# A change to a kernel

A Trainium2 kernel in raw Bass. Each change is traced through the code before it is run; then its result is given, and at the end why.

## The inputs

From the reference program:

~~~python
D_MODEL = 1024
BATCH = 1
SEQ = 256
DEPTH = 2
CTX_LEN = 256
GRID_W = 64
HEAD_DIM = 64
ROPE_THETA = 10000.0
EPS = 1e-6
NEG_INF = -1e30
D_FF = 2816
N_BRANCH = 4
BRANCH_W = 256
WA_Q_HEADS = 4
WA_KV_HEADS = 2
WA_WINDOW = 128
WA_BLOCK = 128
NA_HEADS = 4
NA_ROWS = 8
NA_COLS = 16
NA_QCOLS = 16
NA_KCOLS = 32
GA_Q_HEADS = 4
GA_KV_HEADS = 2
GA_BLOCK = 128
SSM_HEADS = 4
SSM_HEAD_DIM = 64
SSM_GROUPS = 2
SSM_STATE = 128
SSM_CONV = 5
SSM_CHUNK = 128
SSM_INNER = SSM_HEADS * SSM_HEAD_DIM
SSM_CONV_CH = SSM_INNER + 2 * SSM_GROUPS * SSM_STATE
IN_SIZES = (WA_Q_HEADS * HEAD_DIM, WA_KV_HEADS * HEAD_DIM, WA_KV_HEADS * HEAD_DIM,
            NA_HEADS * HEAD_DIM, NA_HEADS * HEAD_DIM, NA_HEADS * HEAD_DIM,
            GA_Q_HEADS * HEAD_DIM, GA_KV_HEADS * HEAD_DIM, GA_KV_HEADS * HEAD_DIM,
            SSM_INNER, SSM_CONV_CH, 2 * SSM_HEADS,
            N_BRANCH * D_MODEL)
kernel_name = 'hybrid_flow_backbone'
~~~

The reference program's inputs, by name, type and shape:

~~~text
x: float32 [1, 256, 1024]
c: float32 [1, 1024]
ctx: float32 [1, 256, 1024]
c_ctx: float32 [1024]
w_mod: float32 [2, 1024, 9216]
b_mod: float32 [2, 9216]
norm_ffn1: float32 [2, 1024]
ffn1_w_gate: float32 [2, 1024, 2816]
ffn1_w_up: float32 [2, 1024, 2816]
ffn1_w_down: float32 [2, 2816, 1024]
norm_mix: float32 [2, 1024]
w_in: float32 [2, 1024, 6920]
b_gate: float32 [2, 4096]
attn_sink: float32 [2, 4]
na_rpb: float32 [2, 4, 15, 31]
qk_norm_q: float32 [2, 64]
qk_norm_k: float32 [2, 64]
ssm_conv_w: float32 [2, 5, 768]
ssm_conv_b: float32 [2, 768]
ssm_dt_bias: float32 [2, 2, 4]
ssm_a_log: float32 [2, 2, 4]
ssm_d: float32 [2, 4]
ssm_norm: float32 [2, 256]
w_branch: float32 [2, 4, 256, 1024]
w_out: float32 [2, 1024, 1024]
norm_ffn2: float32 [2, 1024]
ffn2_w_gate: float32 [2, 1024, 2816]
ffn2_w_up: float32 [2, 1024, 2816]
ffn2_w_down: float32 [2, 2816, 1024]
final_norm: float32 [1024]
~~~

## The kernel

This version passes the check below. Parts that the changes do not touch are left out, as marked.

~~~python
from contextlib import ExitStack
import numpy as np
import concourse.bass as bass
from concourse import mybir
F32 = mybir.dt.float32
F32R = mybir.dt.float32r
ALU = mybir.AluOpType
ACT = mybir.ActivationFunctionType
AX_X = mybir.AxisListType.X
P = 128
LAYERS = 2
D = 1024
DC = D // P
LAT, CTX = 256, 256
TOK = LAT + CTX
FF = 2816
HD = 64
# ... lines 18 to 45 left out
CONST_COLS = {}
# ... lines 47 to 54 left out
def constants():
    c = np.zeros((P, CONSTS), np.float32)
    def put(name, a):
        lo, hi = CONST_COLS[name]
        c[:a.shape[0], lo:hi] = a
# ... lines 60 to 84 left out
    pos = np.arange(LAT)
    axes = np.stack([pos // GRID_W, pos % GRID_W], 0).astype(np.float32)
# ... lines 87 to 97 left out
class Signal:
    def __init__(self, nc, ctx, name, values, by=1):
        self.sem = ctx.enter_context(nc.semaphore(name))
        self.name, self.values, self.by, self.count = name, values, by, 0
    def done(self, ins, step=None):
# ... lines 103 to 107 left out
    def wait(self, eng, step):
        eng.wait_ge(self.sem, self.values.get((self.name, step), self.by))
class Unit:
    def __init__(self, kind, rows, dmas):
        self.kind, self.rows, self.dmas = kind, rows, dmas
SLOTS = 4
SLOT_ROWS = 10
PARTS = [(0, 8), (8, 8), (16, 6)]
# ... lines 116 to 119 left out
PORTIONS = {(0, "in"): (0, 2 * DC, (0,), ()), (0, "gate"): (2 * DC, 3 * DC, (), (0,)), (0, "rest"): (3 * DC, 9 * DC, (1, 2), (1, 2)),
            (1, "in"): (0, 3 * DC, (0,), (0,)), (1, "rest"): (3 * DC, 9 * DC, (1, 2), (1, 2))}
def plan_units():
    units, first = [], {}
    def stage(name, n, kind, rows, dmas=1):
        first[name] = len(units)
        units.extend(Unit(kind, rows, dmas) for _ in range(n))
    for l in range(LAYERS):
        if l == 0:
            stage("mod", MOD_FIRST, "mod", DC)
        for ffn in (1, 2):
            if ffn == 2:
                stage(("in", l), IN_CHUNKS, "product", DC)
                stage(("merge", l), 4 * DC, "product", DC + 2, 2)
                stage(("out", l), DC, "product", DC)
            for part, (_, n) in enumerate(PARTS):
                first["up", l, ffn, part] = len(units)
                for _ in range(2 * n):
                    if (l, ffn, part) in MOD_AT:
                        units.extend(Unit("mod", DC, 1) for _ in range(MOD_AT[l, ffn, part][2]))
                    units.append(Unit("product", DC, 1))
                stage(("down", l, ffn, part), DC, "product", n)
    count, products = [0] * SLOTS, 0
    for u, unit in enumerate(units):
        unit.slot = u % SLOTS
        count[unit.slot] += 16 * unit.dmas
        unit.loaded = count[unit.slot]
        unit.product = products
        products += unit.kind == "product"
    return units, first
def build(nc, values, x, c, ctx_tokens, c_ctx, w_mod, b_mod, norm_ffn1, ffn1_w_gate, ffn1_w_up, ffn1_w_down,
# ... lines 151 to 154 left out
    product_units = [u for u, unit in enumerate(units) if unit.kind == "product"]
    ffn_weights = {1: (ffn1_w_gate, ffn1_w_up, ffn1_w_down), 2: (ffn2_w_gate, ffn2_w_up, ffn2_w_down)}
    with ExitStack() as ctx:
        def sb(name, shape, dt=F32, where=ctx):
            return where.enter_context(nc.sbuf_tensor(name, shape, dt))
        def signal(name, by=1):
            return Signal(nc, ctx, name, values, by)
# ... lines 162 to 165 left out
        w_hi = [sb(f"w_hi{s}", [P, SLOT_ROWS, P], F32R) for s in range(2)]
        w_lo = [sb(f"w_lo{s}", [P, SLOT_ROWS, P], F32R) for s in range(2)]
# ... lines 168 to 192 left out
        tokf = sb("tokf", [P, 4, 8])
        tokb = sb("tokb", [P, 4, 8])
        nct = sb("nct", [P, 4, 8])
        tct = sb("tct", [P, 2, 8])
        tot = sb("tot", [P, 8])
        wdt_raw = sb("wdt_raw", [P, DC, 8])
        wdt_hi = sb("wdt_hi", [P, DC, 8], F32R)
        wdt_lo = sb("wdt_lo", [P, DC, 8], F32R)
        with ExitStack() as region:
            inner_hi = sb("inner_hi", [P, 8, TOK], F32R, region)
            inner_lo = sb("inner_lo", [P, 8, TOK], F32R, region)
        with ExitStack() as region:
            Q = sb("Q", [P, 8, TOK], F32, region)
            with ExitStack() as mixer:
                K = sb("K", [P, 14, TOK], F32, mixer)
                v_tok = sb("v_tok", [P, 4, 4 * P], F32, mixer)
                x_tok = sb("x_tok", [P, 4, 2 * P], F32, mixer)
                k_swap = sb("k_swap", [P, 2, TOK], F32, mixer)
            with ExitStack() as merge:
                y_hi = sb("y_hi", [P, 8, TOK], F32R, merge)
                y_lo = sb("y_lo", [P, 8, TOK], F32R, merge)
        with ExitStack() as region:
            x_in = sb("x_in", [P, 4, D], F32, region)
            pack1 = sb("pack1", [P, LAYERS, P], F32, region)
            cond_in = sb("cond_in", [2 * DC, P], F32, region)
            pack2 = sb("pack2", [PACK2, LAYERS, P], F32, region)
            out_rows = sb("out_rows", [P, 2, D], F32, region)
        bias_rows = nc.dram_tensor("bias_rows", (LAYERS, 4, 2 * ROWS - 1, GRID_W, P), F32, kind="Internal").ap()
        mod_rows = nc.dram_tensor("mod_rows", (LAYERS, 2, 4, MOD_CHUNKS * P), F32, kind="Internal").ap()
        bank = [ctx.enter_context(nc.psum_tensor(f"bank{b}", [P, TOK], F32)) for b in range(8)]
        def const(name):
            lo, hi = CONST_COLS[name]
            return cst[:, lo:hi]
        def chunk(c):
            return Q[:, QCHUNKS.index(c)] if c in QCHUNKS else K[:, KCHUNKS.index(c)]
        loaded = [ctx.enter_context(nc.semaphore(f"loaded{s}")) for s in range(SLOTS)]
# ... lines 229 to 234 stand in the diff
        inner_lo_made = ctx.enter_context(nc.semaphore("inner_lo_made"))
        added = ctx.enter_context(nc.semaphore("added"))
        gate_done = ctx.enter_context(nc.semaphore("gate_done"))
        gated = ctx.enter_context(nc.semaphore("gated"))
        branch_added = ctx.enter_context(nc.semaphore("branch_added"))
        mod_copied = ctx.enter_context(nc.semaphore("mod_copied"))
        mod_stored = ctx.enter_context(nc.semaphore("mod_stored"))
        mod_loads = signal("mod_loads", 16)
        mod_turned = signal("mod_turned")
        start_loads = signal("start_loads", 16)
        const_loads = signal("const_loads", 16)
        cond_loads = signal("cond_loads", 16)
        pack_loads = signal("pack_loads", 16)
        layer_loads = signal("layer_loads", 16)
        bias_loads = signal("bias_loads", 16)
        rows_written = signal("rows_written", 16)
        out_stored = signal("out_stored", 16)
        pe_start = signal("pe_start")
        start_copied = signal("start_copied")
        cond_ready = signal("cond_ready")
        vectors = signal("vectors")
        squares = signal("squares")
        sums = signal("sums")
        roots = signal("roots")
        normed = signal("normed")
        h_hi_made = signal("h_hi_made")
        h_made = signal("h_made")
        act_chain = signal("act_chain")
        dve_chain = signal("dve_chain")
        pool_chain = signal("pool_chain")
        projected = signal("projected")
        prep_done = signal("prep_done")
        prep_read = signal("prep_read")
        prepared = signal("prepared")
        act_read = signal("act_read")
        act_prepared = signal("act_prepared")
# ... lines 271 to 278 left out
        y_stored = signal("y_stored")
# ... lines 280 to 288 left out
        y_made = signal("y_made")
# ... lines 290 to 307 left out
        def first_part(last_layer, t):
            per = 1 if last_layer else 2
            return t // per if t % per == 0 else None
        def second_part(last_layer, t):
            per = 1 if last_layer else 2
            return t // per if t % per == per - 1 else None
# ... lines 314 to 330 left out
        block = ctx.enter_context(nc.Block())
        def tokens(l, name):
            return LAT if l == LAYERS - 1 and name in ("q", "merge", "ffn2") else TOK
        def in_tokens(l, c):
            return tokens(l, "q") if c in QCHUNKS or c >= SC_ else TOK
# ... lines 336 to 339 left out
        for l in range(LAYERS):
            for ffn in (1, 2):
                for part, (_, n) in enumerate(PARTS):
# ... lines 343 to 370 left out
        def _(sp):
            def columns(w, l, col, rows=None, row0=0):
                v = w[l].rearrange("(c p) n -> p c n", p=P)
                if rows is not None:
                    v = v[:, row0:row0 + rows, :]
                return v[:, :, bass.ds(col, P)]
            def load(u, i, per, *sources):
                unit = units[u]
                if u >= SLOTS or not isinstance(i, int):
                    old = units[u - SLOTS + per[0]]
                    if old.kind == "mod":
                        sp.wait_ge(unit_done, u - SLOTS + 1 + i * per[0])
                    else:
                        sp.wait_ge(lo_made, old.product - per[1] + 1 + i * per[1])
                for rows, src in sources:
                    sp.dma_start(raw[unit.slot][:, rows[0]:rows[1], :], src).then_inc(loaded[unit.slot], 16)
# ... lines 387 to 398 left out
            for l in range(LAYERS):
                if l == 0:
                    stage(first["mod"], MOD_FIRST, lambda j: [((0, DC), columns(w_mod, 0, j * P))])
                for ffn in (1, 2):
                    wg, wu, wd = ffn_weights[ffn]
                    if ffn == 2:
                        for pos, col in enumerate(IN_ORDER):
                            load(first["in", l] + pos, 0, (0, 0), ((0, DC), columns(w_in, l, col * P)))
                        u0 = first["merge", l]
                        def merge_unit(k, d, i):
                            load(u0 + k, i, (SLOTS, SLOTS) if not isinstance(i, int) else (0, 0),
                                 ((0, DC), columns(w_in, l, GATE_COL + k * D + d * P)),
                                 ((DC, DC + 2), w_branch[l, k].rearrange("(c p) n -> p c n", p=P)[:, :, bass.ds(d * P, P)]))
                        for k in range(4):
                            merge_unit(k, 0, 0)
                        with sp.Fori(1, DC) as d:
                            for k in range(4):
                                merge_unit(k, d, d)
                        stage(first["out", l], DC, lambda j: [((0, DC), columns(w_out, l, j * P))])
                    for part, (c0, n) in enumerate(PARTS):
                        u0 = first["up", l, ffn, part]
                        extra = MOD_AT.get((l, ffn, part))
                        ahead = extra[2] if extra else 0
                        step = 1 + ahead
                        def turn_loads(i, per):
                            for j in range(4):
                                for q in range(ahead):
                                    load(u0 + step * j + q, i, per, ((0, DC), columns(
                                        w_mod, extra[0], i * (4 * ahead * P) + (extra[1] + ahead * j + q) * P)))
                                load(u0 + step * j + step - 1, i, per,
                                     ((0, DC), columns((wg, wu)[j % 2], l, i * (2 * P) + (c0 + j // 2) * P)))
                        turn_loads(0, (0, 0))
                        with sp.Fori(1, n // 2) as i:
                            turn_loads(i, (4 * step, 4))
                        stage(first["down", l, ffn, part], DC, lambda j: [((0, n), columns(wd, l, j * P, n, c0))])
            for t in range(2):
                start_copied.wait(sp, ("out", t))
                out_stored.done(sp.dma_start(out[0, t * P:(t + 1) * P, :], out_rows[:, t, :]), t)
            out_stored.wait(sp, 1)
        def split_hi(act, n, i=0, per=(0, 0)):
            if n >= len(product_units):
                return
# ... lines 441 to 453 stand in the diff
            body(0)
            if n_turns > 2:
                with eng.Fori(1, n_turns - 1) as i:
                    body(i)
            if n_turns > 1:
                body(n_turns - 1)
        def at(u0, j, i, step=1):
            j = step * j + step - 1
            return (u0 + 4 * step * i + j, 0, (0, 0)) if isinstance(i, int) else (u0 + j, i, (4 * step, 4))
        def step_of(l, ffn, part):
            return 1 + MOD_AT[l, ffn, part][2] if (l, ffn, part) in MOD_AT else 1
        mod_first = {"start": 0}
        n_mod = MOD_FIRST // 4
        for key in sorted(MOD_AT):
            mod_first[key] = n_mod
            n_mod += PARTS[key[2]][1] // 2 * MOD_AT[key][2]
        mod_first["end"] = n_mod
        portion_fours = {(0, "in"): MOD_FIRST // 4, (0, "gate"): mod_first[0, 1, 1], (0, "rest"): mod_first[0, 2, 0],
# ... lines 472 to 490 stand in the diff
                for step in range(DC + 2):
                    for which, ((u, _, _), k) in enumerate(((a, step), (b, step - 2))):
                        if not 0 <= k < DC:
                            continue
                        if which == 0:
                            h_made.wait(pe, (*key, k))
# ... lines 497 to 503 stand in the diff
                            if which == 0 and between:
                                between()
            def h_rhs(n):
                return lambda k: (h_hi[:, k, 0:n], h_lo[:, k, 0:n])
            def sum_square(key, n, k):
                squares.wait(pe, (key, k))
                mm = pe.matmul(bank[6][:, 0:n], const("ones"), wa[:, k % 2, 0:n], start=(k == 0), stop=(k == DC - 1))
                sums.done(mm, (key, k))
            def modulation(u, i, per, j, m):
                unit = units[u]
                pe.wait_ge(loaded[unit.slot], unit.loaded + i * (16 * per[0] // SLOTS))
                if j == 0 and m is not None:
                    pe.wait_ge(mod_copied, m)
                for k in range(DC):
                    rows = slice(32 * (k % 4), 32 * (k % 4) + 32)
                    mm = pe.matmul(bank[7][rows, j * P:(j + 1) * P], cact[:, k, :], raw[unit.slot][:, k, :],
                                   start=(k < 4), stop=(k >= 4))
                mm.then_inc(unit_done, 1)
            def turn_modulation(l, portion):
                mod_loads.wait(pe, (l, portion))
                r0, r1, _, _ = PORTIONS[l, portion]
                n = r1 - r0
                pe.wait_ge(mod_copied, portion_fours[l, portion])
                for s in range(2):
                    for j in range(4):
                        mm = pe.matmul(bank[7][:, s * MOD_CHUNKS + r0:s * MOD_CHUNKS + r1], scores_flat[0:n, (4 * s + j) * P:(4 * s + j + 1) * P],
                                       const("ident")[0:n, 0:n], start=(j == 0), stop=(j == 3))
                mod_turned.done(mm, (l, portion))
            def up(l, ffn, part, n):
                u0, c0 = first["up", l, ffn, part], inner_first[l, ffn, part]
                step = step_of(l, ffn, part)
                if (ffn, part) == (1, 0):
                    vectors.wait(pe, (l, "in"))
                if (l, ffn, part) == (0, 1, 1):
                    vectors.wait(pe, (0, "gate"))
                def body(i):
                    start = 0
                    if part == 0 and isinstance(i, int) and i == 0:
                        m0 = mod_first.get((l, ffn, part))
                        if step == 2:
                            modulation(u0, 0, (0, 0), 0, m0)
                        for j in range(2):
                            pe.wait_ge(silu_done if j == 0 else inner_made, c0)
                        first_pair(at(u0, 0, 0, step), at(u0, 1, 0, step), n, (l, ffn),
                                   (lambda: modulation(u0 + 2, 0, (0, 0), 1, m0)) if step == 2 else None)
                        start = 2
                    for j in range(start, 4):
                        u, ii, per = at(u0, j, i, step)
                        for q in range(step - 1):
                            index = (step - 1) * j + q
                            modulation(u - (step - 1) + q, ii, per, index % 4, i * (step - 1) + (mod_first[l, ffn, part] + index // 4))
# ... lines 555 to 561 stand in the diff
                if key and d > 0:
                    sum_square(key, n, d - 1)
                for args in next_modulation(l, name, d):
                    turn_modulation(*args)
                if key and d == DC - 1:
                    sum_square(key, n, d)
            def down(l, ffn, part, n):
                u0, a0 = first["down", l, ffn, part], add_first[l, (ffn, part)]
                rows = PARTS[part][1]
                last = inner_first[l, ffn, part] + rows
# ... lines 572 to 579 stand in the diff
                    n = in_tokens(l, NORMED[i])
                    if i > 0:
                        act_read.wait(pe, (l, "qk", i - 1))
                    squares.wait(pe, (l, "qk", i))
                    mm = pe.matmul(bank[5][:, 0:n], const("blockones"), wa[:, i % 2, 0:n], start=True, stop=True)
                elif step == "rope":
                    c = ROTATED[i]
                    if i >= 2:
                        prep_read.wait(pe, (l, "rope", i - 2))
                    if c in NORMED:
                        prepared.wait(pe, (l, "qk", NORMED.index(c)))
                    else:
                        projected.wait(pe, (l, c))
                    mm = pe.matmul(bank[6 + i % 2][:, 0:LAT], const("rot"), chunk(c)[:, 0:LAT], start=True, stop=True)
                elif step == "swap":
                    c = SWAPPED[i]
                    prepared.wait(pe, (l, "rope", ROTATED.index(c)))
                    if c == CK:
                        act_read.wait(pe, (l, "qk", 2))
                    else:
                        prep_read.wait(pe, (l, "v", 3))
                    mm = pe.matmul(bank[5][:, :], const("swap"), chunk(c), start=True, stop=True)
                elif step == "v":
                    if i == 0:
                        act_prepared.wait(pe, (l, "swap", 1))
                    else:
                        prep_read.wait(pe, (l, "v", i - 1))
                    projected.wait(pe, (l, VCHUNKS[i]))
                    for t in range(4):
                        mm = pe.transpose(bank[5][:, t * P:(t + 1) * P], chunk(VCHUNKS[i])[:, t * P:(t + 1) * P], const("ident"))
                elif step == "dt":
                    prepared.wait(pe, (l, "wdt"))
                    for k in range(DC):
                        pe.matmul(bank[4][0:8, :], wdt_hi[:, k, :], h_hi[:, k, :], start=(k == 0), stop=False)
                        pe.matmul(bank[4][0:8, :], wdt_hi[:, k, :], h_lo[:, k, :], start=False, stop=False)
                        mm = pe.matmul(bank[4][0:8, :], wdt_lo[:, k, :], h_hi[:, k, :], start=False, stop=(k == DC - 1))
                elif step == "x":
# ... lines 617 to 651 left out
                start_loads.wait(pe, "all")
                for l in range(LAYERS):
                    pe.transpose(bank[0][:, l * P:(l + 1) * P], pack1[:, l, :], const("ident"))
                for l in range(LAYERS):
                    mm = pe.transpose(bank[0][:, 256 + l * PACK2:256 + (l + 1) * PACK2], pack2[:, l, :], const("ident")[0:PACK2, 0:PACK2])
                pe_start.done(mm, "packs")
            for l in range(LAYERS):
                last_layer = l == LAYERS - 1
                if l == 0:
                    cond_ready.wait(pe, "c")
                    cleared.wait(pe, "all")
                    for i in range(MOD_FIRST // 4):
                        for j in range(4):
                            modulation(*at(first["mod"], j, i), j, i or None)
                        if i == 1:
                            turn_packs()
                        for k in start_chunks(i):
                            if k == 0:
                                pack_loads.wait(pe, "all")
                            if k >= 3:
                                start_copied.wait(pe, ("x", k - 3))
                            for t in range(4):
                                mm = pe.transpose(bank[1 + k % 3][:, t * P:(t + 1) * P], x_in[:, t, k * P:(k + 1) * P], const("ident"))
                            pe_start.done(mm, ("x", k))
                            if k > 0:
                                sum_square((0, 1), TOK, k - 1)
                    sum_square((0, 1), TOK, DC - 1)
                    turn_modulation(0, "in")
                for part in range(len(PARTS)):
                    up(l, 1, part, TOK)
                    down(l, 1, part, TOK)
                u0 = first["in", l]
                for pos, c in enumerate(IN_ORDER):
                    if pos >= 4:
                        projected.wait(pe, (l, IN_ORDER[pos - 4]))
                    if pos == 0:
                        const_loads.wait(pe, "all")
# ... lines 689 to 695 stand in the diff
                n_tasks = len(tasks)
                n = tokens(l, "q")
                def mix(job):
                    br, h, st, _ = tasks[2 * job]
                    if job >= 1:
                        y_stored.wait(pe, (l, job - 1))
                    turned_copied.wait(pe, (l, 2 * job + 1))
                    row = HD * (h % 2)
                    v0 = value_column(br, h)
                    tiles = range(4) if st == 0 else range(2, 4)
                    for t in tiles:
                        mm = pe.matmul(bank[4][row:row + HD, 0:LAT], v_tok[:, t, v0:v0 + HD], turned_probs[job % 2][:, t, :],
                                       start=(t == tiles[0]), stop=(t == tiles[-1]))
                    mixed.done(mm, (l, job))
                def spread_sums(h, r):
                    if h > 0 or r > 0:
                        spread.wait(pe, (l, h - 1 + r, 1 - r))
                    mm = pe.matmul(bank[6][:, :], const("sel")[0:8, (4 * r + h) * P:(4 * r + h + 1) * P], dt_t[:, :],
                                   start=True, stop=True)
                    cum_spread.done(mm, (l, h, r))
                for t in range(n_tasks + 5):
                    head = spread_head(first_part(last_layer, t))
                    if t == 0:
                        projected.wait(pe, (l, IN_ORDER[-1]))
                        act_prepared.wait(pe, (l, "swap", 0))
                        prepared.wait(pe, (l, "cumtok", 0))
                    if head is not None:
                        spread_sums(head, 0)
                    if t < n_tasks:
                        br, h, st, qt = tasks[t]
                        if t >= 2:
                            exped.wait(pe, (l, t - 2))
                        row = HD * (h % 2)
                        q = chunk((AQ, BQ, CQ)[br] + h // 2)[row:row + HD, st * LAT + qt * P:st * LAT + (qt + 1) * P]
                        if br == 1:
                            k = chunk(BK + h // 2)
                        elif h // 2 == h % 2:
# ... lines 733 to 738 left out
                    if 2 <= t < n_tasks + 2:
# ... lines 740 to 745 left out
                        turned.done(mm, (l, s))
                    if t % 2 == 0 and 0 <= (t - 4) // 2 < n_tasks // 2:
                        mix((t - 4) // 2)
                    slot = second_part(last_layer, t)
                    head = spread_head(slot)
                    if head is not None:
                        spread_sums(head, 1)
                    found = source_step(behind(slot, 1))
                    if found:
                        step, h, s = found
                        nn = n if s >= 2 else LAT
                        if step > 0:
                            weighed.wait(pe, (l, step - 1))
                        g = h // 2
                        mm = pe.matmul(bank[5][:, 0:nn], chunk(SB_ + g)[:, s * P:(s + 1) * P], chunk(SC_ + g)[:, 0:nn], start=True, stop=True)
                        cb_done.done(mm, (l, step))
                    found = source_step(behind(slot, 2))
                    if found:
                        step, h, s = found
                        nn = n if s >= 2 else LAT
                        if step == 8:
                            ssm_read.wait(pe, (l, "y", 0))
                        weighed.wait(pe, (l, step))
                        row = HD * (h % 2)
                        mm = pe.matmul(bank[7][row:row + HD, 0:nn], x_tok[:, s, h * HD:(h + 1) * HD], weighed_by[step % 2][:, 0:nn],
                                       start=(step % 4 == 0), stop=(step % 4 == 3))
                        ssm_done.done(mm, (l, step))
                for g in range(2):
                    squares.wait(pe, (l, "ssm", g))
                    mm = pe.matmul(bank[6][:, 0:n], const("ones"), wa[:, g, 0:n], start=(g == 0), stop=(g == 1))
                prep_done.done(mm, (l, "ssm"))
                u0 = first["merge", l]
                g0 = l * 4 * DC
                turned_copied.wait(pe, (l, n_tasks - 1))
                def merge_turn(d):
                    straight = isinstance(d, int)
                    for k in range(4):
# ... lines 783 to 805 stand in the diff
                    up(l, 2, part, n)
                    down(l, 2, part, n)
            for t in range(2):
                for half in range(2):
                    for k in range(4 * half, 4 * half + 4):
                        if t == 0:
                            normed.wait(pe, ("final", k))
                        mm = pe.transpose(bank[2 * t + half][:, (k % 4) * P:(k % 4 + 1) * P], X[:, k, t * P:(t + 1) * P], const("ident"))
                    pe_start.done(mm, ("out", t, half))
        @block.scalar
        def _(act):
            def square(key, n, k):
                if k >= 2:
                    sums.wait(act, (key, k - 2))
                squares.done(act.activation(wa[:, k % 2, 0:n], X[:, k, 0:n], ACT.Square), (key, k))
            def root(key, psum_signal, step, psum, dst, scale):
                psum_signal.wait(act, step)
                roots.done(act.activation(dst, psum, ACT.Sqrt, bias=eps_col[0:psum.shape[0], 0:1], scale=scale), key)
            def norm_block(l, which, n, mod_i):
                root((l, which), sums, ((l, which), DC - 1), bank[6][:, 0:n], rstd[:, 0:n], 1.0 / D)
                vectors.wait(act, (l, "in" if mod_i == 0 else "rest"))
                for k in range(DC):
                    normed.wait(act, (l, which, k))
                    for st in streams(n):
                        cols = slice(st * LAT, (st + 1) * LAT)
                        ins = act.activation(h_hi[:, k, cols], wa[:, k % 2, cols], ACT.Identity,
                                             bias=mod[:, 3 * mod_i * DC + k, st:st + 1])
                    h_hi_made.done(ins, (l, which, k))
            def up(l, ffn, part, n):
                u0, c0 = first["up", l, ffn, part], inner_first[l, ffn, part]
                n0 = units[u0].product
                step = step_of(l, ffn, part)
                def body(i):
                    straight = isinstance(i, int)
                    for j in range(4):
                        _, ii, per = at(u0, j, i, step)
                        c = c0 + j // 2
# ... lines 843 to 845 left out
                        split_hi(act, n0 + j + 2 + (4 * i if straight else 0), ii, per)
                        if j % 2 == 0:
                            act.wait_ge(unit_done, u0 + step * (j + 1) + i * (4 * step))
                            if not (straight and c + 2 * i < 2):
                                act.wait_ge(inner_made, i * 2 + (c - 1))
                            act.activation(wa[:, (j // 2) % 2, 0:n], bank[j][:, 0:n], ACT.Silu).then_inc(silu_done, 1)
                        if j % 2 == 1:
                            act.wait_ge(inner_made, i * 2 + (c + 1))
                            act.activation(inner_hi[:, bass.ds(i * 2 + j // 2, 1), 0:n], wb[:, (j // 2) % 2:(j // 2) % 2 + 1, 0:n],
                                           ACT.Copy).then_inc(inner_hi_made, 1)
                turns(act, PARTS[part][1] // 2, body)
            def copy_modulation(done, m):
                act.wait_ge(unit_done, done)
# ... lines 859 to 861 left out
            def block_splits(l, name, u0):
                key, n = next_norm(l, name)
                for d in range(DC):
                    if key and d == 0:
                        act.activation(early_root[:, n_roots[key]:n_roots[key] + 1], eps_col[:, 0:1], ACT.Sqrt)
                    split_hi(act, units[u0].product + d + 2)
# ... lines 868 to 870 left out
            def prepare(l, step, i):
                if step == "square":
                    c = NORMED[i]
                    n = in_tokens(l, c)
# ... lines 875 to 878 left out
                elif step == "qk":
                    n = in_tokens(l, NORMED[i])
# ... lines 881 to 887 left out
                elif step == "conv" and i > 0 or step == "convend":
                    j = i if step == "convend" else i - 1
                    m = in_tokens(l, XS + j)
# ... lines 891 to 925 left out
            for l in range(LAYERS):
# ... lines 927 to 951 left out
                for pos, c in enumerate(IN_ORDER):
                    n = in_tokens(l, c)
                    split_hi(act, units[u0 + pos].product + 2)
                    act.wait_ge(unit_done, u0 + pos + 1)
                    src = bank[pos % 4][:, 0:n]
# ... lines 957 to 966 left out
                    for step, i in PREP.get(pos, ()):
# ... lines 968 to 970 left out
                n_tasks = len(tasks)
                def store_y(job):
                    br, h, st, _ = tasks[2 * job]
                    row = HD * (h % 2)
                    mixed.wait(act, (l, job))
                    y_stored.done(act.activation(chunk((AQ, BQ, CQ)[br] + h // 2)[row:row + HD, st * LAT:(st + 1) * LAT],
# ... lines 977 to 982 left out
                for t in range(n_tasks + 5):
# ... lines 984 to 997 left out
                    if t < n_tasks:
# ... lines 999 to 1008 left out
                    if 2 <= t < n_tasks + 2:
                        s = t - 2
                        _, _, st, qt = tasks[s]
# ... lines 1012 to 1017 left out
                    if t % 2 == 1 and 0 <= (t - 5) // 2 < n_tasks // 2:
# ... lines 1019 to 1033 left out
                for g in range(2):
                    skipped.wait(act, (l, g))
                    squares.done(act.activation(wa[:, g, 0:n], chunk(Z + g)[:, 0:n], ACT.Square), (l, "ssm", g))
                weighed.wait(act, (l, 15))
                y_stored.wait(act, (l, n_tasks // 2 - 1))
                for b, c in enumerate(QCHUNKS):
                    if b == 2:
                        root((l, "ssm"), prep_done, (l, "ssm"), bank[6][:, 0:n], rstd[:, 0:n], 1.0 / 256)
                    if c == Z:
                        ssm_out.wait(act, (l, 1))
                    y_hi_made.done(act.activation(y_hi[:, b, 0:n], chunk(c)[:, 0:n], ACT.Copy), (l, b))
                u0 = first["merge", l]
                n0, g0 = units[u0].product, l * 4 * DC
                def merge_turn(d):
                    straight = isinstance(d, int)
                    for k in range(4):
                        _, ii, per = at(u0, k, d)
                        split_hi(act, n0 + k + 2 + (4 * d if straight else 0), ii, per)
                        act.wait_ge(unit_done, u0 + k + 1 + d * 4)
                        if not (straight and d == 0 and k < 2):
# ... lines 1054 to 1057 left out
                for k in range(DC):
                    act.wait_ge(branch_added, 3 * (l * DC + k + 1))
                    if k == 0:
                        act.wait_ge(unit_done, first["out", l])
                    h_hi_made.done(act.activation(h_hi[:, k, 0:n], Q[:, k, 0:n], ACT.Copy), (l, "merged", k))
# ... lines 1063 to 1075 left out
        def _(dve):
            def link(ins):
                dve_link(dve, ins)
            def split_h(key, n, source, k):
                h_hi_made.wait(dve, (*key, k))
                h_made.done(dve.tensor_tensor(h_lo[:, k, 0:n], source, h_hi[:, k, 0:n].bitcast(F32), ALU.subtract), (*key, k))
            def norm_block(l, which, n, mod_i):
                key = (l, which)
                roots.wait(dve, key)
                link(dve.reciprocal(rstd[:, 0:n], rstd[:, 0:n]))
                for k in range(DC + 1):
                    if k < DC:
                        if k >= 2:
                            h_hi_made.wait(dve, (l, which, k - 2))
                            h_made.wait(dve, (l, which, k - 2))
# ... lines 1091 to 1095 left out
                    if k >= 1:
# ... lines 1097 to 1104 left out
                        h_made.done(ins, (l, which, j))
            def up(l, ffn, part, n):
                u0, c0 = first["up", l, ffn, part], inner_first[l, ffn, part]
                n0 = units[u0].product
                step = step_of(l, ffn, part)
                def body(i):
                    straight = isinstance(i, int)
                    for j in range(4):
                        _, ii, per = at(u0, j, i, step)
                        c = c0 + j // 2
                        b = (j // 2) % 2
                        split_lo(dve, n0 + j + 2 + (4 * i if straight else 0), ii, per)
                        if j % 2 == 1:
                            dve.wait_ge(unit_done, u0 + step * (j + 1) + i * (4 * step))
                            dve.wait_ge(silu_done, i * 2 + (c + 1))
                            if not (straight and c + 2 * i < 2):
                                dve.wait_ge(inner_lo_made, i * 2 + (c - 1))
                            dve.tensor_tensor(wb[:, b, 0:n], bank[j][:, 0:n], wa[:, b, 0:n], ALU.mult).then_inc(inner_made, 1)
                        if j % 2 == 1:
                            dve.wait_ge(inner_hi_made, i * 2 + (c + 1))
                            at_chunk = bass.ds(i * 2 + j // 2, 1)
                            dve.tensor_tensor(inner_lo[:, at_chunk, 0:n], wb[:, b:b + 1, 0:n],
                                              inner_hi[:, at_chunk, 0:n].bitcast(F32), ALU.subtract).then_inc(inner_lo_made, 1)
                turns(dve, PARTS[part][1] // 2, body)
            def add_block(l, name, u0, n, gate_i):
                for d in range(DC):
                    split_lo(dve, units[u0 + d].product + 2)
                    for args in next_modulation(l, name, d):
                        modulation_vectors(*args)
                    dve.wait_ge(unit_done, u0 + d + 1)
# ... lines 1135 to 1156 left out
            def prepare(l, step, i):
                if step in ("v", "rope", "x", "tok", "cum", "tot", "cumtok"):
                    prep_done.wait(dve, (l, step, i))
                if step == "conv":
                    nn = in_tokens(l, XS + i)
# ... lines 1162 to 1175 left out
                elif step == "qk":
                    c = NORMED[i]
                    n = in_tokens(l, c)
# ... lines 1179 to 1216 left out
            for l in range(LAYERS):
                for g in range(2):
                    for half in range(2):
                        rows = slice(half * HD, (half + 1) * HD)
                        head = 4 * l + 2 * g + half
                        ins = dve.tensor_copy(skip_w[rows, l, g:g + 1], skip_all[rows, head:head + 1])
            link(ins)
            for l in range(LAYERS):
# ... lines 1225 to 1242 left out
                for pos in range(IN_CHUNKS):
                    split_lo(dve, units[u0 + pos].product + 2)
                    for step, i in PREP.get(pos, ()):
# ... lines 1246 to 1250 left out
                n_tasks = len(tasks)
                for t in range(n_tasks + 5):
# ... lines 1253 to 1265 left out
                    if t < n_tasks:
# ... lines 1267 to 1279 left out
                    if 1 <= t <= n_tasks:
# ... lines 1281 to 1311 left out
                for b, c in enumerate(QCHUNKS):
                    if b == 2:
                        roots.wait(dve, (l, "ssm"))
# ... lines 1315 to 1320 left out
                    y_made.done(dve.tensor_tensor(y_lo[:, b, 0:nq], chunk(c)[:, 0:nq], y_hi[:, b, 0:nq].bitcast(F32), ALU.subtract), (l, b))
                y_made.wait(dve, (l, 7))
                u0 = first["merge", l]
                n0, g0 = units[u0].product, l * 4 * DC
                def merge_turn(d):
                    straight = isinstance(d, int)
                    for k in range(4):
                        _, ii, per = at(u0, k, d)
                        split_lo(dve, n0 + k + 2 + (4 * d if straight else 0), ii, per)
                        dve.wait_ge(unit_done, u0 + k + 1 + d * 4)
                        dve.wait_ge(gate_done, d * 4 + (g0 + k + 1))
                        merged = Q[:, bass.ds(d, 1), 0:nq]
# ... lines 1333 to 1335 left out
                        if k == 1 and not (straight and d == 0):
                            dve.wait_ge(branch_added, d * 3 + 3 * l * DC)
                        dve.tensor_tensor(merged if k == 0 else work, gate, branch, ALU.mult).then_inc(gated, 1)
                        if k > 0:
# ... lines 1340 to 1342 left out
                            dve.tensor_tensor(merged, merged, work, ALU.add).then_inc(branch_added, 1)
                turns(dve, DC, merge_turn)
                for k in range(DC):
                    split_h((l, "merged"), nq, Q[:, k, 0:nq], k)
# ... lines 1347 to 1352 left out
            roots.wait(dve, "final")
# ... lines 1354 to 1358 left out
        def _(pool):
# ... lines 1360 to 1367 left out
            def load_modulation(l, portion):
                pool.wait_ge(mod_stored, 32 * portion_fours[l, portion])
                r0, r1, _, _ = PORTIONS[l, portion]
                if portion != "in":
                    mod_turned.wait(pool, (l, "gate" if (l, portion) == (0, "rest") else "in"))
                elif l > 0:
                    y_made.wait(pool, (l - 1, 7))
                mod_loads.done(pool.dma_start(scores_flat[0:r1 - r0, :].rearrange("r (q c) -> r q c", c=P),
                                              mod_rows[l].rearrange("s j (r c) -> r (s j) c", c=P)[r0:r1]), (l, portion))
            def small_loads(l):
                if l > 0:
                    y_made.wait(pool, (l - 1, 7))
# ... lines 1380 to 1425 left out
_INS = ['x', 'c', 'ctx', 'c_ctx', 'w_mod', 'b_mod', 'norm_ffn1', 'ffn1_w_gate', 'ffn1_w_up', 'ffn1_w_down',
# ... lines 1427 to 1430 left out
def kernel(**inputs):
# ... lines 1432 to 1438 left out
    for _ in range(2):
# ... lines 1440 to 1446 left out
~~~

## The check

Each version is built for the chip and then run in the instruction-level simulator with its race detector on. The run must end, and the outputs must be finite and agree with the reference within bounds. A version can fail by a data race, a semaphore race, a deadlock, NaN or inf, wrong values, a read of memory that it has not written, or a refusal by the build. The simulator fills memory that was never written with NaN and refuses most reads of bytes that still belong to an earlier tile.

## Change 1, to the kernel above

~~~diff
--- before.py
+++ after.py
@@ -229,6 +229,7 @@
         unit_done = ctx.enter_context(nc.semaphore("unit_done"))
         hi_made = ctx.enter_context(nc.semaphore("hi_made"))
         lo_made = ctx.enter_context(nc.semaphore("lo_made"))
+        hi_used = ctx.enter_context(nc.semaphore("hi_used"))
         silu_done = ctx.enter_context(nc.semaphore("silu_done"))
         inner_made = ctx.enter_context(nc.semaphore("inner_made"))
         inner_hi_made = ctx.enter_context(nc.semaphore("inner_hi_made"))
@@ -441,13 +442,15 @@
             unit = units[product_units[n]]
             act.wait_ge(loaded[unit.slot], unit.loaded + i * (16 * unit.dmas * per[0] // SLOTS))
             if n >= 2:
-                act.wait_ge(unit_done, product_units[n - 2] + 1 + i * per[0])
+                act.wait_ge(hi_used, n - 1 + i * per[1])
             act.activation(w_hi[n % 2][:, 0:unit.rows, :], raw[unit.slot][:, 0:unit.rows, :], ACT.Copy).then_inc(hi_made, 1)
         def split_lo(dve, n, i=0, per=(0, 0)):
             if n >= len(product_units):
                 return
             unit = units[product_units[n]]
             dve.wait_ge(hi_made, n + 1 + i * per[1])
+            if n >= 2:
+                dve.wait_ge(unit_done, product_units[n - 2] + 1 + i * per[0])
             dve.tensor_tensor(w_lo[n % 2][:, 0:unit.rows, :], raw[unit.slot][:, 0:unit.rows, :],
                               w_hi[n % 2][:, 0:unit.rows, :].bitcast(F32), ALU.subtract).then_inc(lo_made, 1)
         def turns(eng, n_turns, body):
@@ -472,19 +475,23 @@
                          (1, "in"): mod_first[1, 1, 0], (1, "rest"): mod_first["end"]}
         @block.tensor
         def _(pe):
-            def product(u, i, per, psum, rows, rhs, before=None, row0=0, signal_it=True):
+            def product(u, i, per, *terms):
                 unit = units[u]
+                s = unit.product % 2
+                pe.wait_ge(hi_made, unit.product + 1 + i * per[1])
+                for psum, row0, rows, rhs, before in terms:
+                    for k in range(rows):
+                        if before:
+                            before(k)
+                        hi, lo = rhs(k)
+                        pe.matmul(psum, w_hi[s][:, row0 + k, :], hi, start=(k == 0), stop=False)
+                        mm = pe.matmul(psum, w_hi[s][:, row0 + k, :], lo, start=False, stop=False)
+                mm.then_inc(hi_used, 1)
                 pe.wait_ge(lo_made, unit.product + 1 + i * per[1])
-                s = unit.product % 2
-                for k in range(rows):
-                    if before:
-                        before(k)
-                    hi, lo = rhs(k)
-                    pe.matmul(psum, w_hi[s][:, row0 + k, :], hi, start=(k == 0), stop=False)
-                    pe.matmul(psum, w_hi[s][:, row0 + k, :], lo, start=False, stop=False)
-                    mm = pe.matmul(psum, w_lo[s][:, row0 + k, :], hi, start=False, stop=(k == rows - 1))
-                if signal_it:
-                    mm.then_inc(unit_done, 1)
+                for psum, row0, rows, rhs, _ in terms:
+                    for k in range(rows):
+                        mm = pe.matmul(psum, w_lo[s][:, row0 + k, :], rhs(k)[0], start=False, stop=(k == rows - 1))
+                mm.then_inc(unit_done, 1)
             def first_pair(a, b, n, key, between=None):
                 for u, i, per in (a, b):
                     pe.wait_ge(lo_made, units[u].product + 1 + i * per[1])
@@ -497,7 +504,9 @@
                         s = units[u].product % 2
                         psum, hi, lo = bank[which][:, 0:n], h_hi[:, k, 0:n], h_lo[:, k, 0:n]
                         pe.matmul(psum, w_hi[s][:, k, :], hi, start=(k == 0), stop=False)
-                        pe.matmul(psum, w_hi[s][:, k, :], lo, start=False, stop=False)
+                        mm = pe.matmul(psum, w_hi[s][:, k, :], lo, start=False, stop=False)
+                        if k == DC - 1:
+                            mm.then_inc(hi_used, 1)
                         mm = pe.matmul(psum, w_lo[s][:, k, :], hi, start=False, stop=(k == DC - 1))
                         if k == DC - 1:
                             mm.then_inc(unit_done, 1)
@@ -555,7 +564,7 @@
                         if not (isinstance(i, int) and i == 0):
                             read = silu_done if j % 2 == 0 else inner_made
                             pe.wait_ge(read, i * 2 + (c0 + j // 2 - 1))
-                        product(*at(u0, j, i, step), bank[j][:, 0:n], DC, h_rhs(n))
+                        product(*at(u0, j, i, step), (bank[j][:, 0:n], 0, DC, h_rhs(n), None))
                 turns(pe, PARTS[part][1] // 2, body)
             def between(l, name, d):
                 key, n = next_norm(l, name)
@@ -572,8 +581,8 @@
                 for d in range(DC):
                     if a0 + d >= 2:
                         pe.wait_ge(added, a0 + d - 1)
-                    product(u0 + d, 0, (0, 0), bank[4 + d % 2][:, 0:n], rows, lambda k: (inner_hi[:, k, 0:n], inner_lo[:, k, 0:n]),
-                            (lambda k: pe.wait_ge(inner_lo_made, last - rows + k + 1)) if d == 0 else None)
+                    product(u0 + d, 0, (0, 0), (bank[4 + d % 2][:, 0:n], 0, rows, lambda k: (inner_hi[:, k, 0:n], inner_lo[:, k, 0:n]),
+                                                (lambda k: pe.wait_ge(inner_lo_made, last - rows + k + 1)) if d == 0 else None))
                     between(l, (ffn, part), d)
             def prepare(l, step, i):
                 if step == "qk":
@@ -689,7 +698,7 @@
                         pe.wait_ge(inner_made, inner_first[l, 1, 2] + PARTS[2][1])
                         first_pair((u0, 0, (0, 0)), (u0 + 1, 0, (0, 0)), TOK, (l, "mix"))
                     if pos >= 2:
-                        product(u0 + pos, 0, (0, 0), bank[pos % 4][:, 0:in_tokens(l, c)], DC, h_rhs(in_tokens(l, c)))
+                        product(u0 + pos, 0, (0, 0), (bank[pos % 4][:, 0:in_tokens(l, c)], 0, DC, h_rhs(in_tokens(l, c)), None))
                     for step, i in PREP.get(pos, ()):
                         prepare(l, step, i)
                 tasks = attention_tasks(last_layer)
@@ -783,23 +792,23 @@
                         if not (straight and d == 0):
                             pe.wait_ge(gated, d * 4 + (g0 + k - 3))
                         u, ii, per = at(u0, k, d)
-                        product(u, ii, per, bank[k][:, 0:n], DC, h_rhs(n), signal_it=False)
-                        if straight and d == 0:
-                            y_made.wait(pe, (l, 2 * k + 1))
-                            if k == 0:
-                                y_stored.wait(pe, (l, n_tasks // 2 - 1))
-                            if k == 2:
-                                roots.wait(pe, (l, "ssm"))
-                        product(u, ii, per, bank[4 + k][:, 0:n], 2, lambda c: (y_hi[:, 2 * k + c, 0:n], y_lo[:, 2 * k + c, 0:n]),
-                                row0=DC)
+                        def before(c):
+                            if straight and d == 0:
+                                y_made.wait(pe, (l, 2 * k + c))
+                                if c == 0 and k == 0:
+                                    y_stored.wait(pe, (l, n_tasks // 2 - 1))
+                                if c == 0 and k == 2:
+                                    roots.wait(pe, (l, "ssm"))
+                        product(u, ii, per, (bank[k][:, 0:n], 0, DC, h_rhs(n), None),
+                                (bank[4 + k][:, 0:n], DC, 2, lambda c: (y_hi[:, 2 * k + c, 0:n], y_lo[:, 2 * k + c, 0:n]), before))
                 turns(pe, DC, merge_turn)
                 u0, a0 = first["out", l], add_first[l, "out"]
                 for d in range(DC):
                     pe.wait_ge(added, a0 + d - 1)
                     if d == 0:
                         pe.wait_ge(gated, g0 + 4 * DC)
-                    product(u0 + d, 0, (0, 0), bank[4 + d % 2][:, 0:n], DC, h_rhs(n),
-                            (lambda k: h_made.wait(pe, (l, "merged", k))) if d == 0 else None)
+                    product(u0 + d, 0, (0, 0), (bank[4 + d % 2][:, 0:n], 0, DC, h_rhs(n),
+                                                (lambda k: h_made.wait(pe, (l, "merged", k))) if d == 0 else None))
                     between(l, "out", d)
                 n = tokens(l, "ffn2")
                 for part in range(len(PARTS)):
~~~

### Trace

1. The hunks, in order.
 - A semaphore `hi_used` is added.
 - `split_hi` now waits on `hi_used >= n - 1 + i * per[1]` instead of on `unit_done`. `split_lo` takes over that `unit_done` wait. Buffers: `w_hi[2]`, `w_lo[2]`, `raw`.
 - `product` takes terms. All hi-weight matmuls come first, behind `hi_made`, with `hi_used` on the last. All `w_lo` matmuls follow, behind `lo_made`, with `unit_done` on the last.
 - `first_pair` increments `hi_used` on the second hi matmul of k = 7.
 - The calls in up, down, in and out are reshaped, with banks, row counts and `before` waits kept.
 - The merge joins two `product` calls into one with two terms, banks k and 4+k. Its y waits become a `before(c)`.

2. The count of `hi_used`. Each product increments it once, in `product` or in `first_pair`. Products 0..n-2 give n-1 increments, which is the wait value. For n = 2 the wait is 1, met by product 0. In a loop with four products per turn, `per[1]` is 4, so turn i adds 4i. In `first_pair`, a's increment comes at step 7 and b's at step 9, both on PE, so the order is a then b. Only TensorE increments it, and the Trainium skill states that matmuls complete in program order. The count closes.

3. PSUM groups. In a plain product, k = 0 starts the group, and the last `w_lo` matmul has `stop=(k == rows - 1)`. In the merge, two groups are open together, in bank k and bank 4+k, for example banks 0 and 4. The Trainium skill's PSUM page says that a first matmul clears the bits of its own 2 KiB bank only, so neither group loses its sum. Same bytes and operands as before, with only the order of the additions changed; values stay right if the data is right.

4. The merge waits. `before(c)` in turn 0 waits `y_made` 2k and then 2k+1, `y_stored` at k = 0 and `roots` at k = 2, all ahead of the first read of `y_hi` and `bank[4 + k]`. `before` runs only in the hi phase, and the lo phase follows on the same queue. Closed: the closure is called inside `product`, while k still has that value.

5. `w_lo`. The DVE write of `w_lo[n % 2]` must follow the lo matmuls of product n-2. The moved line `dve.wait_ge(unit_done, product_units[n - 2] + 1 + i * per[0])` says exactly that. PE reads `w_lo` behind `lo_made >= unit.product + 1`. Closed.

6. Can the moved wait deadlock? In the down block, DVE at step d runs `split_lo` for product d+2, waiting for product d; product d needs `lo_made` of d, done two steps before, and `added` of d-2. In up, step j waits for product j, whose lo part was made two steps earlier. Formerly `hi_made` of n already implied the same `unit_done`. No cycle appears.

7. `w_hi`, the buffer whose guard was weakened. It has two readers: PE (both hi matmuls) and DVE, in `w_hi[n % 2][:, 0:unit.rows, :].bitcast(F32)` of `split_lo`. The old guard, `unit_done` of n-2, implied `lo_made` of n-2, hence that the DVE read was over. `hi_used` of n-2 needs only `hi_made` of n-2, since PE waits for `lo_made` after `mm.then_inc(hi_used, 1)`. Question: does something else order `split_lo(n-2)` before `split_hi(n)`?

8. Up, local products 0, 1, 2, ... `first_pair` waits `lo_made` of both 0 and 1, so `split_hi` of 2 and 3 are covered. At j = 2 ACT writes product 4 over product 2's `w_hi[0]`. ACT at j = 1 has waited `inner_made >= c + 1`. DVE increments that at its j = 1, after `split_lo(2)` and `split_lo(3)` on its strict-FIFO queue. At j = 3 the same signal covers product 3. In the next turn, j = 0 needs `split_lo(4)` (DVE step 2), and ACT has observed DVE step 3. Up closes, through the activation chain.

9. Down. The first two writes are covered by the last `inner_made` of up, which followed `split_lo` of down 0 and 1. For d >= 2 PE waits `added >= a0 + d - 1` before product d. DVE's step d-2 holds `split_lo(d)` before its work on product d-2. The line that increments `added` is left out; if it is DVE's add, this covers down too.

10. The in-projection, local products 0, 1, 2, ... ACT at pos runs `split_hi(pos + 2)` and then `act.wait_ge(unit_done, u0 + pos + 1)`. DVE at pos runs `split_lo(pos + 2)` and then its PREP work.
 - pos 0 and 1 write products 2 and 3 over 0 and 1. `first_pair` has waited for `lo_made` of both. Covered.
 - pos 2 writes product 4 over product 2 in the same `w_hi` half. ACT has seen `unit_done` of products 0 and 1, so `lo_made` of 0 and 1. It then waits for `hi_used` of product 2.
 - PE's product 2 waits only for `hi_made` of 2 before its hi matmuls. For pos < 4 there is no `projected` wait, and `h_rhs` has no `before`.
 - `loaded` for unit 4 adds nothing: the SP load waits for `lo_made` of unit 0, four units back.

11. So at pos 2, ACT's `act.activation(w_hi[n % 2]...)` for product 4 has no printed order after DVE's `split_lo` of product 2, which reads the old contents. DVE's read starts only after `unit_done` of product 0, and nothing in the printed chain makes PE or ACT wait for its end. PREP's table and ACT lines 957–966 are left out. A PREP step might supply an order at some position, but at pos 0 and 1 little has been projected yet.

12. A middle position, pos 10. ACT writes product 12 over product 10. It has seen `unit_done` of 9, so `lo_made` through 9. PE's wait `projected` of pos 6 names a step whose bank ACT is printed reading (`src`), and does not reach DVE's `split_lo(10)`. DVE reaches `split_lo(10)` at its pos 8, after the PREP work of pos 7. If that work is slow and no left-out line orders them, PE can still finish the hi matmuls of product 10, and ACT then overwrites `w_hi` under DVE's subtraction. The consequence would be a wrong `w_lo`, but the unordered accesses come first.

13. The merge, briefly. PE's `gated` wait before product k names four products earlier, which reaches DVE's `split_lo` of k-2 only; `split_lo` of k is not covered by it. ACT lines 1054–1057 are left out, so this stays a second possible place.

14. Weighing. Counts, PSUM groups, `w_lo` and deadlock all close. The missing order is write-after-read on `w_hi`: the new guard speaks for PE's hi reads and not for DVE's. Up is saved by `inner_made`, and down probably by `added`. The in-projection of layer 0 has no such chain and is met first. The forecast is a data race reported on `w_hi` between ACT's copy and DVE's subtract.

Verdict before the run: it fails with a data race (chance of passing: 13 in 100).

### Result

The version failed with a data race.

~~~text
RaceCondition: Single-core race (core 0)
WRITE(w_hi0) without proper synchronization with prior op READ(w_hi0) which is DVE instruction #293, but this WRITE is only synchronized with DVE instructions through #292.
Prior Instruction I-17363 : DVE TensorTensor wait:S[unit_done]>=147 out=[dt.float32r@w_lo0_set:[[1280, 128], [1, 1024]]] in=[dt.float32@raw0_set:[[1280, 128], [1, 1024]], dt.float32@w_hi0_set:[[1280, 128], [1, 1024]]] op=AluOpType.subtract  update:S[lo_made]++1
Current Instruction I-13837 : ACT Activation wait:S[hi_used]>=77 out=[dt.float32r@w_hi0_set:[[1280, 128], [1, 1024]]] in=[dt.float32@raw2_set:[[1280, 128], [1, 1024]], 0, 1, 0] func=ActivationFunctionType.Copy  update:S[hi_made]++1
~~~

## Trying a fix

Steps 11 and 12 found it. The WRITE's `hi_used>=77` is n - 1 for product 78; the READ, behind `unit_done>=147`, is DVE's subtract for product 76, two earlier in `w_hi0`. Both sit in layer 0's in-projection, products from 68. All `split_hi` callers share the guard.

~~~diff
--- before.py
+++ after.py
@@ -444,4 +444,5 @@
             if n >= 2:
                 act.wait_ge(hi_used, n - 1 + i * per[1])
+                act.wait_ge(lo_made, n - 1 + i * per[1])
             act.activation(w_hi[n % 2][:, 0:unit.rows, :], raw[unit.slot][:, 0:unit.rows, :], ACT.Copy).then_inc(hi_made, 1)
         def split_lo(dve, n, i=0, per=(0, 0)):
~~~

`lo_made >= n - 1` counts `split_lo` of products 0 to n-2, so ACT now follows both readers of `w_hi`, in the merge as well. The old `unit_done` of n-2 already implied this count, so no new cycle arises, and the wait for PE's `w_lo` matmuls stays off ACT. The remaining risk is an order in left-out lines that PE's earlier start or ACT's weaker wait dropped. Chance of passing: 87 in 100.

The patched version passed the check.

The run confirms that the patch cures the fault under the check; the patched version was not run on a chip. The wait is redundant where `inner_made` already orders ACT behind DVE, as in later overwrites in up. ACT no longer overwrites `w_hi` ahead of DVE's subtraction, but still need not await PE's `w_lo` matmuls. Moving PE's `lo_made` wait back ahead of the hi matmuls would also order it, at the cost of their early start.

## Why change 1 failed

A buffer's writer must be ordered after every read of the old contents: the rule follows from the code and is borne out by the message. Before the change, `unit_done` of product n-2 came after PE had waited for its `lo_made`, so one wait covered both PE's reads and DVE's. A chip would be exposed too: the Trainium skill's overview says engines run in parallel and synchronise only through semaphores. A late subtraction would then give a wrong `w_lo` (not run).

The trace in hindsight. The trace's forecast was right, and step 7 decided it by counting DVE as a second reader of `w_hi`; steps 10 to 12 placed it in the in-projection.

Step 8's "Up closes" is false on the printed chain. Its argument starts from `first_pair`, which within up only part 0 uses. In parts 1 and 2, product n0 is split by DVE at down step 6. PE's `added` wait before down step 7 reaches only DVE's step 5, if `added` counts one per step, so the first overwrites stay unordered there unless left-out lines order them. Step 14's "Up is saved by `inner_made`" repeats that slip.

The first run confirms step 12's mechanism, with ACT at position 8 instead of 10. Step 11's position 2 and step 13's merge are not named by the message. The patched version's `split_hi` covers all of these. Step 9 rested on a left-out `added` line. Step 4 is wrong in a detail: PE writes `bank[4 + k]` and does not read it, and the wait for `y_made` 2k+1 now comes after the hi-weight matmuls of c = 0. Each chunk's wait still precedes the matmuls that read that chunk of `y_hi`.

To carry over. When a buffer's reuse wait is moved to an earlier signal, list every engine that reads the buffer and check that the new signal, or another order that the writer already has, follows each read. Here `hi_used` followed PE's reads but not DVE's subtraction.
